# A change to a kernel

A Trainium2 kernel in raw Bass. Each change is traced through the code before it is run; then its result is given, and at the end why.

## The inputs

From the reference program:

~~~python
D_MODEL = 1024
BATCH = 1
SEQ = 256
DEPTH = 2
DEC_BATCH = 8
DEC_SEQ = 8
PAST_LEN = 2048
PAGE_SIZE = 128
BRANCH_W = D_MODEL
N_BRANCH = 3
D_FF = ((8 * D_MODEL // 3 + 127) // 128) * 128
CHUNK = 128
EPS = 1e-6
RET_HEADS = 8
RET_DK = BRANCH_W // RET_HEADS
RET_DV = BRANCH_W // RET_HEADS
RET_GN_EPS = 1e-5
ROPE_BASE = 10000.0
SSM_HEADDIM = 64
SSM_HEADS = BRANCH_W // SSM_HEADDIM
SSM_GROUPS = 2
SSM_STATE = 128
CONV_W = 4
CONV_DIM = BRANCH_W + 2 * SSM_GROUPS * SSM_STATE
RWKV_HEADDIM = 64
RWKV_HEADS = BRANCH_W // RWKV_HEADDIM
LORA_W = 64
LORA_A = 64
LORA_G = 128
RWKV_PROJ = 3 * BRANCH_W + LORA_W + LORA_A + LORA_G
RWKV_GN_EPS = 64e-5
N_MEM = 256
X_HEADS = 4
X_HEAD_DIM = D_MODEL // X_HEADS
RET_PROJ = 4 * BRANCH_W
SSM_PROJ = BRANCH_W + CONV_DIM + SSM_HEADS
GATE_PROJ = N_BRANCH * D_MODEL
PROJ = RET_PROJ + SSM_PROJ + RWKV_PROJ + GATE_PROJ
PROJ_SPLITS = [RET_PROJ, RET_PROJ + SSM_PROJ, RET_PROJ + SSM_PROJ + RWKV_PROJ]
~~~

The reference program's inputs, by name, type and shape:

~~~text
x_prompt: float32 [1, 256, 1024]
x_sample: float32 [8, 8, 1024]
mem_prompt: float32 [1, 256, 1024]
state_ret: float32 [2, 8, 8, 128, 128]
state_ssm: float32 [2, 8, 16, 64, 128]
state_conv: float32 [2, 8, 3, 1536]
state_rwkv: float32 [2, 8, 16, 64, 64]
state_shift: float32 [2, 8, 1, 3328]
cache_mem_k: float32 [2, 8, 256, 4, 256]
cache_mem_v: float32 [2, 8, 256, 4, 256]
ffa_norm: float32 [2, 1024]
ffa_w1: float32 [2, 1024, 2816]
ffa_w3: float32 [2, 1024, 2816]
ffa_w2: float32 [2, 2816, 1024]
mix_norm: float32 [2, 1024]
w_in: float32 [2, 1024, 13072]
ssm_conv_w: float32 [2, 4, 1536]
ssm_conv_b: float32 [2, 1536]
ssm_dt_bias: float32 [2, 16]
ssm_a_log: float32 [2, 16]
ssm_d: float32 [2, 16]
ssm_norm: float32 [2, 1024]
rwkv_mu: float32 [2, 3328]
rwkv_w0: float32 [2, 1024]
rwkv_w_w2: float32 [2, 64, 1024]
rwkv_a0: float32 [2, 1024]
rwkv_w_a2: float32 [2, 64, 1024]
rwkv_w_g2: float32 [2, 128, 1024]
rwkv_k_k: float32 [2, 1024]
rwkv_k_a: float32 [2, 1024]
rwkv_r_k: float32 [2, 16, 64]
rwkv_lnx_g: float32 [2, 1024]
rwkv_lnx_b: float32 [2, 1024]
w_branch: float32 [2, 3, 1024, 1024]
w_out: float32 [2, 1024, 1024]
xattn_norm: float32 [2, 1024]
mem_norm: float32 [2, 1024]
xattn_wq: float32 [2, 1024, 1024]
xattn_wk: float32 [2, 1024, 1024]
xattn_wv: float32 [2, 1024, 1024]
xattn_wo: float32 [2, 1024, 1024]
ffb_norm: float32 [2, 1024]
ffb_w1: float32 [2, 1024, 2816]
ffb_w3: float32 [2, 1024, 2816]
ffb_w2: float32 [2, 2816, 1024]
final_norm: float32 [1024]
~~~

## The kernel

This version passes the check below. Parts that the changes do not touch are left out, as marked.

~~~python
from contextlib import ExitStack, nullcontext
import math
import numpy as np
import concourse.bass as bass
from concourse import mybir
from concourse.alu_op_type import AluOpType as ALU
F32, F32R = mybir.dt.float32, mybir.dt.float32r
ACT = mybir.ActivationFunctionType
AX_X = mybir.AxisListType.X
P = 128
D = 1024
KT = D // P
L = 2
TP = 256
NS, SL = 8, 8
T = TP + NS * SL
DFF = 2816
FT = DFF // P
EPS, RET_EPS, RWKV_EPS = 1e-6, 1e-5, 64e-5
PAST = 2048
NMEM = 256
# ... lines 22 to 29 left out
RING = 4
# ... lines 31 to 40 left out
SEGS = [("ffa13", 2 * FT), ("ffa2", FT), ("pad2", 2), ("rwkv", RT), ("pad3", 2), ("fill_rwkv", 20), ("ssm", 1 + CB), ("pad", 3),
# ... lines 42 to 44 left out
BASE = {}
_n = 0
for _s, _c in SEGS:
    BASE[_s] = _n
# ... lines 49 to 51 left out
AHEAD = 2
SPLIT = []
# ... lines 54 to 60 left out
RANK = {_p: _i for _i, _p in enumerate(SPLIT)}
# ... lines 62 to 67 left out
def constants():
# ... lines 69 to 101 left out
    r = np.ones(T)
# ... lines 103 to 105 left out
    r = np.ones(T)
# ... lines 107 to 133 left out
class Marks:
    def __init__(self, sem, names):
        self.sem = sem
        self.value = {n: i + 1 for i, n in enumerate(names)}
        self.hits = 0
        assert len(self.value) == len(names)
    def hit(self, name):
        self.hits += 1
        assert self.value[name] == self.hits, (name, self.value[name], self.hits)
        return self.hits
class Engine:
# ... lines 145 to 150 left out
    def mark(self, ins, marks, name):
        value = marks.hit(name)
        ins.then_inc(marks.sem, 1)
        self.eng.wait_ge(marks.sem, value)
    def wait(self, marks, name):
        self.eng.wait_ge(marks.sem, marks.value[name])
    def restart(self):
        self.eng.sem_clear(self.own)
        self.n = 0
NORMS = ["ffa", "mix", "mem", "xattn", "ffb"]
SUMS = ["mix", "mem", "xattn", "ffb"]
# ... lines 162 to 168 stand in the diff
TBS = [(0, 128), (128, 128), (256, 64)]
def two_ahead(first, then, n):
    return [(first, 0), (first, 1)] + [s for b in range(n) for s in ((then, b), (first, b + 2)) if s[1] < n]
def levels_of(c):
    return list(range(1, (SLEVELS if c == NCH else LEVELS) + 1))
# ... lines 174 to 204 left out
def ssd_steps(engine):
# ... lines 206 to 224 left out
    if engine == "A":
        out += ["z", "sq", "root"]
# ... lines 227 to 262 left out
def build(nc, ins, outs):
    with ExitStack() as ctx:
        def sem(name):
            return ctx.enter_context(nc.semaphore(name))
# ... lines 267 to 282 left out
        mp = ctx.enter_context(nc.psum_tensor("mixer_banks", [P, 4, 512], F32))
# ... lines 284 to 304 left out
        def K(name, lo=0, hi=P):
            a, n = CONST[name]
            return const[lo:hi, a:a + n]
# ... lines 308 to 327 left out
        nsq = R(KT, T)
# ... lines 329 to 339 left out
        mem = R(KT, NMEM)
        msq = R(KT, NMEM)
        R = Region(0, 6 * KT * T)
        aq, ao, xsq = R(KT, T), R(KT, T), R(KT, T)
# ... lines 344 to 399 left out
        seg, sco = R(2, 4, P), R(2, 4, P)
# ... lines 401 to 430 left out
        chunk_done, psum_free = sem("chunk_done"), sem("psum_free")
# ... lines 432 to 440 left out
               [("par_here", 1), ("shift_here", 1), ("conv_here", 1), ("lora_here", 1), ("rwkv_states_here", NS), ("ssd_states_here", NS),
                ("ret_states_here", NS), ("rettab_here", 1), ("mem_here", 1), *((f"{kv}_here{b}", 1) for kv in "kv" for b in range(NS)),
                ("shift_stored", 1), ("x_stored", 1), ("x_back", 1), ("ssd_stored", 1), ("ssd_back", 1), ("z_back", 1), ("vg_back", 1), ("gates_back", 2), ("stored", SAVES)]}
        def arrived(eng, layer, name, count=None):
# ... lines 445 to 451 stand in the diff
        all_marks = []
        def marks(name, items):
# ... lines 454 to 460 stand in the diff
        low_here = marks("low_parts", [(t, part) for t in PAIRS for part in PARTS])
        lora_mm, lora_act = marks("lora_products", list(range(KT))), marks("lora_sigmoids", ["in"] + list(range(KT)))
        pre_v = marks("prep_vector", ["c", ("kkmax", 0), ("kkmax", 1), "rk", "mixed", "bonus", "done"])
        pre_a = marks("prep_scalar", [("squares", 0), ("squares", 1), "e", "e3", "norms"])
        pre_p = marks("prep_sums", [("kkss", 0), ("kkss", 1), "rks"])
        rw = {e: marks(f"rwkv_{n}", rwkv_steps(e)) for e, n in (("P", "products"), ("V", "vector"), ("A", "copies"))}
        hn = ["rw", "ret"]
        hn_p = marks("headnorm_sums", [(t, k) for t in hn for k in ("mean", "var")])
        hn_a = marks("headnorm_scalar", [("rw", "sq"), ("rw", "root"), ("ret", "sq"), ("ret", "logs"), ("ret", "root")])
        hn_v = marks("headnorm_vector", [("rw", "centred"), ("rw", "tail"), ("rw", "done"), ("ret", "centred"), ("ret", "done")])
        cv_v = marks("conv_filtered", list(range(CB)))
        cv_first = marks("conv_first_tap", list(range(CB)))
        cv_a = marks("conv_silu", list(range(CB)))
        ss = {e: marks(f"ssd_{n}", ssd_steps(e)) for e, n in (("P", "products"), ("V", "vector"), ("A", "scalar"))}
        rt = {e: marks(f"ret_{n}", ret_steps(e)) for e, n in (("P", "products"), ("V", "vector"), ("A", "scalar"))}
        gate_open = marks("gate_sigmoids", [0, 1, 2])
        at = {e: marks(f"att_{n}", att_steps(e)) for e, n in (("P", "products"), ("V", "vector"), ("A", "scalar"))}
        layer_sems = ([chunk_done, psum_free, weights_high, weights_split, high_used, gated, acts_high, acts_low, squared, own_act, own_dve] + w_here + [blocks_zeroed, rw_saved] + fill_stored
                      + [m.sem for m in all_marks])
        evacuated = {s: RING + BASE[s] + c for s, c in SEGS}
        def splits(eng, split_chunk, start, count, work, unit=RING, step=1, at_=0):
            def turn(i, c, whole):
                for d in range(step):
                    if d == at_:
                        work(i, c)
                    if whole or start + c + AHEAD + d in RANK:
                        split_chunk(i, unit, start + c + AHEAD + d)
            n = (count - AHEAD) // unit
# ... lines 489 to 492 left out
            for c in range(max(n, 0) * unit, count, step):
# ... lines 494 to 500 left out
        def low_free(eng, i, unit, pos):
            if not isinstance(i, int):
                eng.wait_ge(chunk_done, i * unit + (pos - AHEAD + 1))
            elif RANK[pos] >= AHEAD:
                eng.wait_ge(chunk_done, SPLIT[RANK[pos] - AHEAD] + 1)
        block = ctx.enter_context(nc.Block())
        @block.sync
        def _(sp):
            sp.dma_start(x, ins["x"]).then_inc(x_here, 16)
            sp.dma_start(const[:], ins["const"]).then_inc(x_here, 16)
            def load(layer, slot, src, at, wait):
                if wait is not None:
                    sp.wait_ge(chunk_done, wait)
                n = src.shape[-1]
                sp.dma_start(ring[:, slot, 0:n], src[layer, at]).then_inc(w_here[slot], 16)
# ... lines 516 to 518 left out
            with sp.Fori(0, L) as layer:
                at8 = at2 = 0
                filled = []
                for name, count in SEGS:
                    src, at0 = (ins["w2"], at2) if name in ("ffa2", "ffb2") else (ins["w"], at8)
                    b = BASE[name]
                    if name in RAW:
                        for c in range(b, b + count):
                            sp.wait_ge(chunk_done, c - RING + 1)
# ... lines 528 to 563 left out
        def _(pool):
            def save(dst, src):
                pool.dma_start(dst, src).then_inc(dma["stored"][0], 16)
                return 1
            def weights(i, unit, pos):
                slot = RANK[pos] % AHEAD
                pool.wait_ge(weights_high, i * unit + (RANK[pos] + 1))
                low_free(pool, i, unit, pos)
                nc.gpsimd.tensor_tensor(w_low[:, slot], ring[:, pos % RING, 0:D], w_high[:, slot].bitcast(F32),
                                        ALU.subtract).then_inc(weights_split, 1)
# ... lines 574 to 579 left out
            with pool.Fori(0, L) as l:
# ... lines 581 to 583 left out
                pool.wait_ge(psum_free, evacuated["ffa2"])
                first_weights("rwkv")
                pool.memset(bd, 0.0).then_inc(blocks_zeroed, 1)
                pool.wait_ge(n_full.sem, n_full.value[("mix", PARTS[-1])])
# ... lines 588 to 594 left out
                pool.wait_ge(pre_v.sem, pre_v.value["mixed"])
                pool.dma_start(outs["shift"][l], sh_out).then_inc(dma["shift_stored"][0], 16)
                fill("fill_rwkv", AHEAD + 2, PREP_FILLS + AHEAD)
                for g in GROUPS:
                    pool.wait_ge(rw["V"].sem, rw["V"].value[(NCH - 1, "done", g)])
# ... lines 600 to 603 left out
                pool.wait_ge(rw["V"].sem, rw["V"].value[("updated", KT - 1)])
# ... lines 605 to 614 left out
                pool.wait_ge(hn_v.sem, hn_v.value[("rw", "done")])
# ... lines 616 to 618 left out
                pool.wait_ge(cv_first.sem, cv_first.value[CB - 1])
# ... lines 620 to 624 left out
                pool.wait_ge(ss["V"].sem, ss["V"].value[(1, "state")])
                n += save(outs["p_ssm"][l], sst)
                for t, b in enumerate(IN_PAIRS):
                    if t == NS // 2:
                        pool.wait_ge(ss["V"].sem, ss["V"].value["done"])
                        pool.dma_start(outs["ssd"], rb).then_inc(dma["ssd_stored"][0], 16)
                    pool.wait_ge(ss["V"].sem, ss["V"].value[("updated", t)])
# ... lines 632 to 639 left out
                pool.wait_ge(rt["V"].sem, rt["V"].value[(1, 1, "out")])
                n += save(outs["p_ret"][l], Sp)
                for j in range(4):
                    if j == 1:
                        for s in range(STAGES):
                            pool.wait_ge(fill_stored[s], 16 * (FILLED // STAGES))
                        pool.wait_ge(hn_v.sem, hn_v.value[("ret", "done")])
# ... lines 647 to 650 left out
                    pool.wait_ge(rt["V"].sem, rt["V"].value[("update", j)])
# ... lines 652 to 656 left out
                pool.dma_start(mem, ins["mem"]).then_inc(dma["mem_here"][0], 16)
# ... lines 658 to 661 left out
                pool.wait_ge(psum_free, evacuated["rwkv_out"])
# ... lines 663 to 666 left out
                pool.wait_ge(psum_free, evacuated["memk"])
                n += save(outs["mk"][l], kT)
                pool.wait_ge(psum_free, evacuated["memv"])
                n += save(outs["mv"][l], vf)
                pool.wait_ge(low_here.sem, low_here.value[("xattn", PARTS[-1])])
# ... lines 672 to 674 left out
                pool.wait_ge(at["P"].sem, at["P"].value[("v", 1)])
                load_k(3)
                load_v(3)
                pool.wait_ge(psum_free, evacuated["xq"])
                load_k(4)
                load_v(4)
                for b in (6, 7):
                    pool.wait_ge(at["P"].sem, at["P"].value[("s", 2 * NX + b - 6)])
                    load_k(b)
                for b in (5, 6, 7):
                    pool.wait_ge(at["P"].sem, at["P"].value[("o", 2 * NX + b - 5)])
# ... lines 686 to 693 left out
        def _(pe):
            mm, tr = nc.tensor.matmul, nc.tensor.transpose
            def projection(seg, n=T, tag=None):
                b, count = BASE[seg], dict(SEGS)[seg]
                def chunk(s, c, first):
                    pe.wait_ge(weights_high, c + (RANK[b] + 1))
                    pe.wait_ge(psum_free, c + (b + 1))
                    slot, dst = (RANK[b] + s) % AHEAD, gp[:, s, 0:n]
                    w = lambda k: slice(k * P, (k + 1) * P)
                    if first is True and tag:
                        for k in range(KT):
                            if k % 2 == 0:
                                need(high_here, (tag, k // 2))
                            mm(dst, w_high[:, slot, w(k)], in_high[:, k, 0:n], start=(k == 0), stop=False)
                        pe.wait_ge(weights_split, c + (RANK[b] + 1))
                        for k in range(KT - 1):
                            mm(dst, w_low[:, slot, w(k)], in_high[:, k, 0:n], start=False, stop=False)
                        for k in range(KT):
                            if k % 2 == 0:
                                need(low_here, (tag, k // 2))
                            ins_ = mm(dst, w_high[:, slot, w(k)], in_low[:, k, 0:n], start=False, stop=False)
                        ins_.then_inc(high_used, 1)
                        ins_ = mm(dst, w_low[:, slot, w(KT - 1)], in_high[:, KT - 1, 0:n], start=False, stop=True)
                    else:
                        for k in range(KT):
                            mm(dst, w_high[:, slot, w(k)], in_high[:, k, 0:n], start=(k == 0), stop=False)
                            mm(dst, w_high[:, slot, w(k)], in_low[:, k, 0:n], start=False, stop=False)
                        pe.wait_ge(weights_split, c + (RANK[b] + 1))
                        for k in range(KT):
                            ins_ = mm(dst, w_low[:, slot, w(k)], in_high[:, k, 0:n], start=False, stop=(k == KT - 1))
# ... lines 724 to 736 stand in the diff
                        if LORA_AFTER <= c < LORA_AFTER + KT:
                            lora(c - LORA_AFTER)
                        if c in (15, 17):
                            key_norms((c - 15) // 2)
                    return
                with pe.Fori(0, count // RING) as i:
                    for s in range(RING):
# ... lines 744 to 758 stand in the diff
                    pos = BASE[seg] + c
                    pe.wait_ge(weights_high, RANK[pos] + 1)
                    if seg == "fill_ssd" or c >= PREP_FILLS:
                        pe.wait_ge(psum_free, RING + pos)
                    elif c < 2:
                        pe.wait_ge(psum_free, RING + BASE["rwkv"] + RT - 2)
                    else:
                        pe.wait_ge(psum_free, RING + pos - 1)
                    slot, dst = RANK[pos] % AHEAD, fill_bank(seg, c)
# ... lines 768 to 771 left out
                    pe.wait_ge(weights_split, RANK[pos] + 1)
# ... lines 773 to 777 left out
                    ins_.then_inc(chunk_done, 1)
                filled[seg] += count
            def fill_evacuated(seg):
                pe.wait_ge(psum_free, RING + BASE[seg] + filled[seg])
            def second_ff(seg):
                b, g0 = BASE[seg], gate_base[seg]
                for c in range(FT):
                    pe.wait_ge(weights_high, RANK[b] + c + 1)
                    slot = (RANK[b] + c) % AHEAD
                    here = [(j, *divmod(c * KT + j, FT)) for j in range(KT)]
# ... lines 788 to 795 left out
                    pe.wait_ge(weights_split, RANK[b] + c + 1)
                    for j, i, k in here:
                        dst, w = gp[:, i % RING, 0:T], slice(j * P, (j + 1) * P)
                        ins_ = mm(dst, w_low[:, slot, w], act_high[:, k], start=False, stop=(k == FT - 1))
# ... lines 800 to 819 stand in the diff
            def need(m, name):
                pe.wait_ge(m.sem, m.value[name])
            def lora(i):
                if i == 0:
# ... lines 824 to 830 left out
                hit(mm(bank(2)[:, 0:T], lora_w[:, 1, c], gd, start=True, stop=True), lora_mm, i)
            def key_norms(half):
                need(pre_a, ("squares", half))
                if half:
# ... lines 835 to 837 left out
                for q in range(4):
                    ins_ = mm(bank(q)[:, 0:T], K("bones"), E3[:, 4 * half + q], start=True, stop=True)
                hit(ins_, pre_p, ("kkss", half))
            def tile_sums(marks_, name, table, src):
                for k in range(5):
                    ins_ = mm(bank(k), table, flat(src)[:, 512 * k:512 * k + 512], start=True, stop=True)
                hit(ins_, marks_, name)
            def gate_chunks(start, end):
                for c in range(start, end):
                    pos = BASE["gates"] + c
                    pe.wait_ge(weights_high, RANK[pos] + 1)
                    pe.wait_ge(psum_free, RING + (pos - 2 if c >= 3 else BASE["gates"]))
                    slot, dst = RANK[pos] % AHEAD, gate_bank(c)
# ... lines 851 to 854 left out
                    pe.wait_ge(weights_split, RANK[pos] + 1)
# ... lines 856 to 860 left out
                    ins_.then_inc(chunk_done, 1)
            def rwkv():
# ... lines 863 to 870 left out
                def heads(dst, w, src, start=True, stop=True):
                    for hh in range(2):
                        r_ = head_rows(hh)
                        ins_ = mm(dst[r_], w[r_], src[r_], start=start, stop=stop)
                    return ins_
                def crossed(dst, w, src):
                    for hh in range(2):
                        r_ = head_rows(hh)
                        ins_ = mm(dst[head_rows(1 - hh)], w[r_], src[r_], start=True, stop=True)
# ... lines 880 to 998 left out
            def ssd():
                V, A, M = ss["V"], ss["A"], ss["P"]
                def turn(tb):
# ... lines 1002 to 1012 left out
                    for g in range(2):
                        at_ = (2 + g) * P
# ... lines 1015 to 1080 left out
                for tb, (c0, n) in enumerate(TBS):
                    for q in range(1, 4):
                        at_ = (4 * tb + q) * 16
# ... lines 1084 to 1119 left out
            def retention():
                V, A, M = rt["V"], rt["A"], rt["P"]
                pe.wait_ge(psum_free, evacuated["ret"])
# ... lines 1123 to 1200 left out
                need(hn_a, ("ret", "sq"))
                tile_sums(hn_p, ("ret", "var"), K("ones"), hsq)
# ... lines 1203 to 1207 left out
            def attention():
                V, A, M = at["V"], at["A"], at["P"]
                pe.wait_ge(psum_free, evacuated["xq"])
                def run(name, u):
# ... lines 1212 to 1223 left out
                    if name == "s":
# ... lines 1225 to 1228 left out
                        if kind == "p":
                            for k in range(2):
                                ins_ = mm(bank(u % 2)[:, 0:NMEM], aq[:, 2 * hd + k, a * P:(a + 1) * P], kT[:, 2 * hd + k],
                                          start=(k == 0), stop=(k == 1))
                        else:
                            arrived(pe, layer, f"k_here{a}")
                            t0_ = TP + 32 * (a // 4)
                            for hd_ in range(NX):
                                for k in range(2):
                                    ins_ = mm(bank(u % 2)[32 * hd_:32 * hd_ + 32, 0:NMEM], aq[:, 2 * hd_ + k, t0_:t0_ + 32],
# ... lines 1239 to 1246 left out
                    if name == "o":
# ... lines 1248 to 1256 left out
                        else:
                            arrived(pe, layer, f"v_here{a}")
                            for hd_ in range(NX):
                                rows = slice(32 * hd_, 32 * hd_ + 32)
                                for m in range(2):
                                    ins_ = mm(bank(6 + a // 4)[rows, 0:NMEM], probT[:, u % 2, m, rows],
                                              vc[a][:, m, hd_ * NMEM:(hd_ + 1) * NMEM],
                                              start=(a % 4 == 0 and m == 0), stop=(a % 4 == 3 and m == 1),
                                              tile_position=(0, 32 * hd_), skip_group_check=True)
                    hit(ins_, M, (name, u))
                for name, u in att_steps("P"):
# ... lines 1268 to 1277 stand in the diff
                second_ff("ffa2")
                projection("rwkv", tag="mix")
                rwkv()
                projection("ssm")
                pe.wait_ge(psum_free, evacuated["ssm"])
                pe.sem_inc(chunk_done, 3)
                ssd()
                projection("ret")
                retention()
# ... lines 1287 to 1300 stand in the diff
                layer_end(pe, layer)
        @block.scalar
        def _(act_):
            A_ = Engine(act_, own_act)
            f = nc.scalar.activation
            def need(m, name):
                act_.wait_ge(m.sem, m.value[name])
# ... lines 1308 to 1310 left out
            def weights(i, unit, pos):
                s, slot = pos % RING, RANK[pos] % AHEAD
                act_.wait_ge(w_here[s], i * (16 * unit // RING) + 16 * (pos // RING + 1))
                if RANK[pos] >= AHEAD:
                    act_.wait_ge(high_used, i * unit + (RANK[pos] - AHEAD + 1))
                f(w_high[:, slot], ring[:, s, 0:D], ACT.Copy).then_inc(weights_high, 1)
            def first_weights(seg):
                for c in range(AHEAD):
                    weights(0, RING, BASE[seg] + c)
            def stream(seg, work=lambda i, c: None, step=1):
                splits(act_, weights, BASE[seg], dict(SEGS)[seg], work, RING, step)
            def high_parts(tag, src, full=None):
                if tag != "ffa":
                    act_.wait_ge(chunk_done, BASE[PAIRS[tag]])
                for part in PARTS:
                    if full is not None:
                        need(full, (tag, part))
                    g = slice(2 * part, 2 * part + 2)
                    A_.mark(f(in_high[:, g, 0:src.shape[-1]], src[:, g], ACT.Copy), high_here, (tag, part))
            def norm(tag):
                nc.scalar.preload_act_table_set("natural_log_exp_and_others")
                if tag == "ffa":
                    act_.wait_ge(layer_sums, layer + 1)
# ... lines 1334 to 1342 stand in the diff
                    act_.wait_ge(chunk_done, i * RING + (b + c + 1))
                    f(sil[:, c // 2 % 2, :], gp[:, c % RING, 0:T], ACT.Silu).then_inc(gated, 1)
                    weights(i, RING, b + c + AHEAD)
                    weights(i, RING, b + c + AHEAD + 1)
                    act_.wait_ge(psum_free, i * RING + (RING + b + c + 2))
                    f(act_high[:, i * 2 + c // 2, :], act[:, i * 2 + c // 2, :], ACT.Copy).then_inc(acts_high, 1)
                n = 2 * FT // RING - 1
                with act_.Fori(0, n) as i:
                    for c in range(0, RING, 2):
                        silu(i, c)
                for c in range(n * RING, 2 * FT, 2):
                    silu(0, c)
                act_.wait_ge(gated, g0 + FT)
                second = {"ffa13": "ffa2", "ffb13": "ffb2"}[seg]
                for c in range(FT):
                    if c + AHEAD < FT:
                        weights(0, RING, BASE[second] + c + AHEAD)
                    for i in range(KT):
# ... lines 1361 to 1367 stand in the diff
                    i, pos = FILLS[seg] + c, BASE[seg] + c
                    act_.wait_ge(chunk_done, pos + 1)
                    if i >= STAGES:
                        act_.wait_ge(fill_stored[i % STAGES], 16 * (i // STAGES))
                    f(stage[:, i % STAGES], fill_bank(seg, c), ACT.Copy).then_inc(psum_free, 1)
                    weights(0, RING, pos + AHEAD)
                filled[seg] += count
            def rwkv_columns():
                b = BASE["rwkv"]
# ... lines 1377 to 1383 left out
                def keys(i):
                    act_.wait_ge(psum_free, RING + b + 3 + i)
                    A_(f(Bt[:, i], kk_[:, i], ACT.Copy, scale=PR("k_k", i)))
                    square = f(E3[:, i], kk_[:, i], ACT.Square, scale=PR("k_k", i))
                    A_.mark(square, pre_a, ("squares", i // 4)) if i % 4 == 3 else A_(square)
                for c in range(RT):
                    if c == 2:
                        act_.wait_ge(psum_free, RING + b + 2)
# ... lines 1392 to 1411 left out
                    weights(0, RING, SPLIT[RANK[b] + c + AHEAD])
            def gate_weights(c):
                weights(0, RING, BASE["gates"] + c)
            def gate_copy(c):
                act_.wait_ge(chunk_done, BASE["gates"] + c + 1)
# ... lines 1417 to 1419 left out
            def rw_headnorm(sq, root, eps):
                need(hn_v, ("rw", "centred"))
                A_.mark(f(sq, hsrc["rw"], ACT.Square), hn_a, ("rw", "sq"))
# ... lines 1423 to 1431 left out
            def ret_headnorm(sq, root, eps):
# ... lines 1433 to 1452 left out
            def rwkv():
                fill("fill_rwkv", PREP_FILLS - 4)
                need(pre_v, "done")
                act_.wait_ge(blocks_zeroed, 1)
# ... lines 1457 to 1487 left out
            def ssm_columns():
# ... lines 1489 to 1496 left out
                act_.wait_ge(rw_saved, 1)
# ... lines 1498 to 1501 left out
                for c in range(1 + CB):
                    if AHEAD <= c < 1 + CB - AHEAD:
                        weights(0, RING, b + c + AHEAD)
                    act_.wait_ge(chunk_done, b + c + 1)
# ... lines 1506 to 1508 left out
                    else:
                        i = c - 1
                        if i >= 4:
                            act_.wait_ge(cv_a.sem, cv_a.value[i - 4])
# ... lines 1513 to 1529 left out
                act_.wait_ge(psum_free, evacuated["ssm"])
                silus(1 + CB)
                nc.scalar.preload_act_table_set("exp_and_others")
            def ssd():
# ... lines 1534 to 1557 left out
                A_.mark(f(z, xc[:, 0:8], ACT.Square), A, "sq")
# ... lines 1559 to 1561 left out
            def retention():
                V, A, M = rt["V"], rt["A"], rt["P"]
                arrived(act_, layer, "vg_back")
                act_.wait_ge(psum_free, evacuated["ret"])
# ... lines 1566 to 1573 left out
            def attention():
                V, A, M = at["V"], at["A"], at["P"]
                for name, u in att_steps("A"):
# ... lines 1577 to 1580 left out
                    if name == "exp":
# ... lines 1582 to 1584 left out
                        A_.mark(f(prob[:, u % 2], bank(u % 2)[:, 0:NMEM], ACT.Exp, bias=amax[:, u:u + 1], scale=XSCALE,
# ... lines 1586 to 1592 left out
            act_.wait_ge(x_here, 32)
            for part in PARTS:
                f(nsq[:, 2 * part:2 * part + 2], x[:, 2 * part:2 * part + 2], ACT.Square).then_inc(first_squares, 1)
            with act_.Fori(0, L) as layer:
                norm("ffa")
                weights(0, RING, BASE["ffa13"])
                high_parts("ffa", h, n_full)
                weights(0, RING, BASE["ffa13"] + 1)
                silus("ffa13")
                norm("mix")
                high_parts("mix", h, n_full)
# ... lines 1604 to 1607 left out
                stream("ret")
# ... lines 1609 to 1612 left out
                stream("ret_out")
                arrived(act_, layer, "ssd_back")
                high_parts("ssd", rb_back)
                arrived(act_, layer, "gates_back")
                gate(1)
                stream("ssd_out")
                gate(2)
                arrived(act_, layer, "mem_here")
                A_.mark(f(msq, mem, ACT.Square), n_sq, "mem")
                high_parts("rwkv", rc)
                stream("rwkv_out")
                act_.wait_ge(psum_free, evacuated["rwkv_out"])
# ... lines 1625 to 1634 stand in the diff
                stream("memv")
                high_parts("xattn", xh, n_full)
                stream("xq")
                attention()
# ... lines 1639 to 1647 stand in the diff
                act_.wait_ge(psum_free, evacuated["ffb2"])
                layer_end(act_, layer)
                A_.n = 0
            act_.wait_ge(layer_sums, L + 1)
            f(nroot, mp[:, 0, 0:T], ACT.Ln, bias=K("eps")[:, 0:1], scale=1.0 / D).then_inc(final_root, 1)
            act_.wait_ge(final_root, 1)
            f(ninv, nroot, ACT.Exp, scale=-0.5).then_inc(final_inv, 1)
        @block.vector
        def _(dve):
# ... lines 1657 to 1659 left out
            def need(m, name):
                dve.wait_ge(m.sem, m.value[name])
            def scale_all(dst, src, gain, inv, marked=None, m=None):
                for k in range(KT):
                    ins_ = stt(dst[:, k, :], src[:, k, :], PR(gain, k), inv, ALU.mult, ALU.mult)
# ... lines 1665 to 1669 left out
            def weights(i, unit, pos):
                slot = RANK[pos] % AHEAD
                dve.wait_ge(weights_high, i * unit + (RANK[pos] + 1))
                low_free(dve, i, unit, pos)
                tt(w_low[:, slot], ring[:, pos % RING, 0:D], w_high[:, slot].bitcast(F32), ALU.subtract).then_inc(weights_split, 1)
            def first_weights(seg):
                for c in range(AHEAD):
                    weights(0, RING, BASE[seg] + c)
            def low_parts(tag, src):
                for part in PARTS:
                    g = slice(2 * part, 2 * part + 2)
                    need(high_here, (tag, part))
                    n = src.shape[-1]
                    V_.mark(tt(in_low[:, g, 0:n], src[:, g], in_high[:, g, 0:n].bitcast(F32), ALU.subtract), low_here, (tag, part))
            def normed(tag, src, dst, inv):
                need(n_root, tag)
                for part in PARTS:
                    for k in (2 * part, 2 * part + 1):
                        ins_ = stt(dst[:, k, :], src[:, k, :], PR(tag + "_norm", k), inv, ALU.mult, ALU.mult)
                    V_.mark(ins_, n_full, (tag, part))
            def evacuate(seg, body, step=1, count=None, start=0, split_chunk=weights):
                b = BASE[seg] + start
                count = dict(SEGS)[seg] if count is None else count
                V_.restart()
                def work(i, c):
                    dve.wait_ge(chunk_done, i * RING + (b + c + step))
                    body((b + c) % RING, i * (RING // step) + c // step).then_inc(psum_free, step)
                    if not isinstance(i, int) and c + step == RING:
                        V_.restart()
                if seg in RAW:
                    with dve.Fori(0, count // RING) as i:
                        for c in range(0, RING, step):
                            work(i, c)
                else:
                    splits(dve, split_chunk, b, count, work, RING, step, step - 1)
                dve.wait_ge(psum_free, RING + b + count)
            def gated_product(seg):
                b, g0 = BASE[seg], gate_base[seg]
                def product(i, c):
                    j = c // 2 % 2
                    weights(i, RING, b + c + AHEAD)
                    dve.wait_ge(chunk_done, i * RING + (b + c + 2))
# ... lines 1712 to 1714 left out
                    weights(i, RING, b + c + AHEAD + 1)
                    dve.wait_ge(acts_high, i * 2 + (g0 + c // 2 + 1))
                    tt(act_low[:, i * 2 + c // 2, :], a, act_high[:, i * 2 + c // 2, :].bitcast(F32), ALU.subtract).then_inc(acts_low, 1)
                n = 2 * FT // RING - 1
# ... lines 1719 to 1721 left out
                for c in range(n * RING, 2 * FT, 2):
                    product(0, c)
                dve.wait_ge(psum_free, evacuated[seg])
            def second_ff(seg):
                b = BASE[seg]
                V_.restart()
                for c in range(FT):
                    if c + AHEAD < FT:
                        weights(0, RING, b + c + AHEAD)
                    for i in range(KT):
                        if (FT * i + FT - 1) // KT == c:
# ... lines 1733 to 1739 stand in the diff
                return lambda s, i: ts(dst[:, i, :], gp[:, s, 0:n], 1.0, None, ALU.mult)
            def rotate(s, i):
                cur, dst, swapped = gp[:, s, 0:T], qkvg[:, i, :], turned[:, s % 2]
                V_(tt(swapped[0:64], cur[64:128], K("sin", 64, 128), ALU.mult))
                V_(tt(swapped[64:128], cur[0:64], K("sin", 0, 64), ALU.mult))
# ... lines 1745 to 1755 left out
            def rwkv_columns():
                b = BASE["rwkv"]
                V_.restart()
                for c in range(RT):
                    dve.wait_ge(chunk_done, b + c + 1)
# ... lines 1761 to 1770 left out
            def centre(tag, src, n):
                need(hn_p, (tag, "mean"))
                (b0, b1), (v0, v1) = sum_spans(), spans(src)
                V_(stt(v0, b0, -1.0 / n, v0, ALU.mult, ALU.add))
                V_.mark(stt(v1, b1, -1.0 / n, v1, ALU.mult, ALU.add), hn_v, (tag, "centred"))
            def prepare_rwkv(c):
                (b0, b1), (r0_, r1_), (v0, v1) = sum_spans(), spans(rr), spans(vv)
                if c in (16, 18):
                    half = (c - 16) // 2
                    need(pre_p, ("kkss", half))
                    V_.mark(ts(E3[:, 4 * half:4 * half + 4], mp[:, 0:4, 0:T], 1e-24, None, ALU.max), pre_v, ("kkmax", half))
                if c == 16:
                    need(pre_a, ("squares", 1))
# ... lines 1784 to 1970 left out
            def ssm_columns():
# ... lines 1972 to 1977 left out
                dve.wait_ge(psum_free, RING + BASE["ssm"] + 1)
# ... lines 1979 to 2101 left out
            def retention():
# ... lines 2103 to 2163 left out
                def updated(j):
                    need(M, ("update", j))
                    for h in range(2):
                        s2 = Sr[:, j + 4 * h].rearrange("p a b -> p (a b)").rearrange("p (a b) -> p a b", b=512)
                        ins_ = tt(s2, s2, mp[:, 2 * h:2 * h + 2, :], ALU.add)
# ... lines 2169 to 2177 left out
                low = lambda c: weights(0, RING, BASE["gates"] + c)
# ... lines 2179 to 2207 left out
            def attention():
                V, A, M = at["V"], at["A"], at["P"]
                for name, u in att_steps("V"):
                    kind, a, hd = UNITS[u]
                    if name == "max":
                        need(M, ("s", u))
                        V_(nc.vector.reduce_max(amax[:, u:u + 1], bank(u % 2)[:, 0:NMEM], AX_X))
# ... lines 2215 to 2221 left out
                    if name == "ot":
                        need(M, ("o", u))
                        V_.mark(copy(otok[:, a // 4], bank(6 + a // 4)[:, 0:NMEM]), V, ("ot", u))
# ... lines 2225 to 2228 left out
                    if name == "o" and kind == "s":
                        need(M, ("turn", u))
                        t0_ = TP + 32 * (a // 4)
                        for d in range(2):
                            ins_ = copy(ao[:, d:8:2, t0_:t0_ + 32],
# ... lines 2234 to 2239 stand in the diff
                normed("ffa", x, h, ninv)
                weights(0, RING, BASE["ffa13"])
                low_parts("ffa", h)
                weights(0, RING, BASE["ffa13"] + 1)
                V_(ts(omu[:], par[:, PF["mu"][0]:PF["mu"][0] + RT], -1.0, 1.0, ALU.mult, ALU.add))
                V_(ts(one_less[:], par[:, PF["k_a"][0]:PF["k_a"][0] + KT], -1.0, 1.0, ALU.mult, ALU.add))
                gated_product("ffa13")
                second_ff("ffa2")
                normed("mix", x, h, ninv)
                low_parts("mix", h)
# ... lines 2250 to 2254 left out
                dve.wait_ge(psum_free, evacuated["ssm"])
                dve.sem_inc(psum_free, 3)
                ssd()
                dve.wait_ge(weights_split, RANK[BASE["ret"]] + AHEAD)
                evacuate("ret", rotate)
                arrived(dve, layer, "ssd_stored")
                retention()
# ... lines 2262 to 2272 stand in the diff
                evacuate("memv", to(vf, NMEM))
                low_parts("xattn", xh)
# ... lines 2275 to 2281 stand in the diff
                second_ff("ffb2")
                layer_end(dve, layer)
                V_.n = 0
            dve.wait_ge(final_inv, 1)
            scale_all(h, x, "final_norm", ninv).then_inc(final_done, 1)
# ... lines 2287 to 2295 left out
def kernel(**inputs):
# ... lines 2297 to 2310 left out
    eight = lambda w: _chunks(w).reshape(L, KT, P, FT, P).transpose(0, 1, 3, 2, 4).reshape(
        L, FT, KT, P, P).transpose(0, 1, 3, 2, 4).reshape(L, FT, P, D)
    col = lambda a: np.swapaxes(a.reshape(L, -1, P), 1, 2)
    par = np.zeros((L, P, NPF), np.float32)
    for name in ("ffa_norm", "mix_norm", "xattn_norm", "ffb_norm", "mem_norm", "ssm_norm", "k_k", "k_a", "r_k",
                 "lnx_g", "lnx_b", "w0", "a0", "mu", "conv_w", "conv_b", "final_norm", "ssm_d"):
        a, n = PF[name]
        src = {"final_norm": lambda: np.tile(g["final_norm"][None], (L, 1)),
               "ssm_d": lambda: np.repeat(g["ssm_d"], 64, axis=1),
               "conv_w": lambda: g["ssm_conv_w"].reshape(L, -1), "conv_b": lambda: g["ssm_conv_b"]}
        v = src[name]() if name in src else (g[name] if name in g else g["rwkv_" + name]).reshape(L, -1)
# ... lines 2322 to 2325 left out
    arrays = {
# ... lines 2327 to 2338 left out
        "mem": _tiles(g["mem_prompt"][0].T),
        "kc": _tiles(t_(g["cache_mem_k"].reshape(L, NS, NMEM, D), 0, 1, 3, 2)),
        "vc": t_(g["cache_mem_v"].reshape(L, NS, 2, P, D), 0, 1, 3, 2, 4),
    }
    shapes = {"x": (P, KT, T), "ssd": (P, KT, T), "fill": (P, FILLED, T),
              "y": (P, KT, T), "shift": (L, P, RT, NS + 1), "p_rwkv": (L, P, KT, C64), "s_rwkv": (L, NS, P, KT, C64),
              "p_conv": (L, P, CB, 3), "s_conv": (L, P, CB, NS, 3), "p_ssm": (L, P, D), "s_ssm": (L, NS, P, D),
              "p_ret": (L, P, KT, P), "s_ret": (L, NS, P, KT, P), "mk": (L, P, KT, NMEM), "mv": (L, P, KT, NMEM)}
    nc = bacc.Bacc("TRN2", target_bir_lowering=False, num_devices=1)
    arrays = {"in_" + k: np.ascontiguousarray(v) for k, v in arrays.items()}
    ins = {k[3:]: nc.dram_tensor(k, v.shape, F32, kind="ExternalInput").ap() for k, v in arrays.items()}
# ... lines 2350 to 2366 left out
~~~

## The check

Each version is built for the chip and then run in the instruction-level simulator with its race detector on. The run must end, and the outputs must be finite and agree with the reference within bounds. A version can fail by a data race, a semaphore race, a deadlock, NaN or inf, wrong values, a read of memory that it has not written, or a refusal by the build. The simulator fills memory that was never written with NaN and refuses most reads of bytes that still belong to an earlier tile.

## Change 1, to the kernel above

~~~diff
--- before.py
+++ after.py
@@ -162,7 +162,8 @@
 PAIRS = {"ffa": "ffa13", "mix": "rwkv", "ret": "ret_out", "ssd": "ssd_out", "rwkv": "rwkv_out", "out": "out",
          "mem": "memk", "xattn": "xq", "xo": "xo", "ffb": "ffb13"}
 PARTS = range(4)
-SQUARED = {"ffa2": 0, "xo": KT, "ffb2": 2 * KT}
+SQUARED = {"ffa2": 0, "out": KT, "xo": 2 * KT, "ffb2": 3 * KT}
+ADDED = {"ffa2": "mix", "out": "xattn", "xo": "ffb", "ffb2": "next"}
 GROUPS = (0, 1)
 SAMPLES = list(range(NS))
 IN_PAIRS = [0, 4, 1, 5, 2, 6, 3, 7]
@@ -445,7 +446,7 @@
             s, whole = dma[name]
             eng.wait_ge(s, layer * whole + (whole if count is None else 16 * count))
             eng.sem_inc(waits_taken, 1)
-        squared, first_squares, layer_sums = sem("squared"), sem("first_squares"), sem("layer_sums")
+        squared, first_squares, first_added, layer_sums = sem("squared"), sem("first_squares"), sem("first_added"), sem("layer_sums")
         final_root, final_inv, final_done = (sem(f"final_{n}") for n in ("root", "inv", "done"))
         layer_done, next_layer, sp_own, final_out = (sem("layer_done"), sem("next_layer"), sem("sp_own"),
                                                      sem("final_out"))
@@ -454,7 +455,8 @@
             m = Marks(sem(name), items)
             all_marks.append(m)
             return m
-        n_sq, n_sum = marks("norm_squares", ["mem", "xattn"]), marks("norm_sums", SUMS)
+        n_sq, n_sum = marks("norm_squares", ["mem"]), marks("norm_sums", SUMS)
+        n_add = marks("squares_added", ["mix", "mem", "xattn", "ffb", "next"])
         n_root = marks("norm_roots", NORMS)
         n_full = marks("normed", [(t, part) for t in NORMS for part in PARTS])
         high_here = marks("high_parts", [(t, part) for t in PAIRS for part in PARTS])
@@ -724,13 +726,6 @@
                             if k == 0:
                                 ins_.then_inc(high_used, 1)
                     ins_.then_inc(chunk_done, 3 if seg == "rwkv" and first == "last" else 1)
-                    if seg in SQUARED and c:
-                        square_sum(seg, c - 1)
-                if seg in SQUARED:
-                    for c in range(count):
-                        chunk(c % RING, c, c == 0)
-                    last_square_sum(seg)
-                    return
                 if seg == "rwkv":
                     for c in range(count):
                         chunk(c % RING, c, "last" if c == count - 1 else c == 0)
@@ -744,15 +739,15 @@
                         chunk(s, i * RING + s, s == 0)
                 for c in range(count - count % RING, count):
                     chunk(c % RING, c, False)
-            def square_sum(seg, i):
-                pe.wait_ge(squared, SQUARED[seg] + i + 1)
-                return mm(mp[:, 0, 0:T], K("ones"), nsq[:, i], start=(i == 0), stop=(i == KT - 1))
-            def last_square_sum(seg):
-                ins_ = square_sum(seg, KT - 1)
+            def square_sums(seg, sq):
+                need(n_add, ADDED[seg])
+                mm(mp[:, 0, 0:T], K("ones"), sq[:, 0], start=True, stop=False)
+                pe.wait_ge(squared, SQUARED[seg] + KT)
+                ins_ = mm(mp[:, 0, 0:T], K("ones"), sq[:, KT - 1], start=False, stop=True)
                 if seg == "ffb2":
                     ins_.then_inc(layer_sums, 1)
                 else:
-                    hit(ins_, n_sum, {"ffa2": "mix", "xo": "ffb"}[seg])
+                    hit(ins_, n_sum, ADDED[seg])
             filled = dict.fromkeys(FILLS, 0)
             def fill(seg, count):
                 for c in range(filled[seg], filled[seg] + count):
@@ -800,20 +795,7 @@
                         if j == 0:
                             ins_.then_inc(high_used, 1)
                     ins_.then_inc(chunk_done, 3 if c == FT - 1 and seg == "ffa2" else 1)
-                    for i in range(KT - 1):
-                        if (FT * i + FT - 1) // KT == c - 1:
-                            square_sum(seg, i)
-                last_square_sum(seg)
-            def sums(marks_, name, table, src, n=T, waits=(), at_=0):
-                for m, v in waits:
-                    pe.wait_ge(m, v)
-                for k in range(KT):
-                    ins_ = mm(mp[:, at_, 0:n], table, src(k), start=(k == 0), stop=(k == KT - 1))
-                ins_.then_inc(marks_.sem, 1)
-                marks_.hit(name)
-            def norm(tag, sq, n=T):
-                sums(n_sum, tag, K("ones"), lambda k: sq[:, k, :], n, [(n_sq.sem, n_sq.value[tag])],
-                     1 if tag == "mem" else 0)
+                square_sums(seg, nsq)
             def hit(ins_, m, name):
                 ins_.then_inc(m.sem, 1)
                 m.hit(name)
@@ -1268,10 +1250,9 @@
                     run(name, u)
                 need(V, ("o", len(UNITS) - 1))
             pe.wait_ge(x_here, 32)
-            for k in range(KT):
-                pe.wait_ge(first_squares, k // 2 + 1)
-                ins_ = mm(mp[:, 0, 0:T], K("ones"), nsq[:, k, :], start=(k == 0), stop=(k == KT - 1))
-            ins_.then_inc(layer_sums, 1)
+            pe.wait_ge(first_added, 1)
+            mm(mp[:, 0, 0:T], K("ones"), nsq[:, 0], start=True, stop=False)
+            mm(mp[:, 0, 0:T], K("ones"), nsq[:, 1], start=False, stop=True).then_inc(layer_sums, 1)
             with pe.Fori(0, L) as layer:
                 projection("ffa13", tag="ffa")
                 pe.wait_ge(psum_free, evacuated["ffa13"])
@@ -1287,14 +1268,16 @@
                 projection("ret_out", tag="ret")
                 projection("ssd_out", tag="ssd")
                 projection("rwkv_out", tag="rwkv")
-                norm("mem", msq, NMEM)
+                need(n_add, "mem")
+                hit(mm(mp[:, 1, 0:NMEM], K("ones"), msq[:, 0], start=True, stop=True), n_sum, "mem")
                 projection("out", tag="out")
                 projection("memk", NMEM, "mem")
-                norm("xattn", xsq)
+                square_sums("out", xsq)
                 projection("memv", NMEM)
                 projection("xq", tag="xattn")
                 attention()
                 projection("xo", tag="xo")
+                square_sums("xo", nsq)
                 projection("ffb13", tag="ffb")
                 pe.wait_ge(psum_free, evacuated["ffb13"])
                 second_ff("ffb2")
@@ -1334,9 +1317,13 @@
                 else:
                     need(n_sum, tag)
                 rsqrt(nroot, mp[:, 0, 0:T], ninv, n_root, tag)
-            def square(seg, i, evacuations):
+            def square(seg, sq, i, evacuations):
                 act_.wait_ge(psum_free, RING + BASE[seg] + evacuations)
-                f(nsq[:, i], x[:, i], ACT.Square).then_inc(squared, 1)
+                f(sq[:, i], x[:, i], ACT.Square).then_inc(squared, 1)
+            def squares(seg, sq):
+                for c in range(KT):
+                    weights(0, RING, SPLIT[RANK[BASE[seg]] + c + AHEAD])
+                    square(seg, sq, c, c + 1)
             def silus(seg):
                 b, g0 = BASE[seg], gate_base[seg]
                 def silu(i, c):
@@ -1361,7 +1348,7 @@
                         if (FT * i + FT - 1) // KT == c:
                             if i == KT - 1 and seg == "ffa13":
                                 first_weights("rwkv")
-                            square(second, i, 2 * (i + 1) if i < KT - 1 else FT + (2 if seg == "ffa13" else 0))
+                            square(second, nsq, i, 2 * (i + 1) if i < KT - 1 else FT + (2 if seg == "ffa13" else 0))
             filled = dict.fromkeys(FILLS, 0)
             def fill(seg, count):
                 for c in range(filled[seg], filled[seg] + count):
@@ -1625,10 +1612,8 @@
                 high_parts("out", merged)
                 need(n_sum, "mem")
                 rsqrt(mroot, mp[:, 1, 0:NMEM], minv, n_root, "mem")
-                stream("out")
+                squares("out", xsq)
                 high_parts("mem", mem, n_full)
-                act_.wait_ge(psum_free, evacuated["out"])
-                A_.mark(f(xsq, x, ACT.Square), n_sq, "xattn")
                 stream("memk")
                 need(n_sum, "xattn")
                 rsqrt(xroot, mp[:, 0, 0:T], xinv, n_root, "xattn")
@@ -1639,9 +1624,7 @@
                 need(at["V"], ("o", len(UNITS) - 1))
                 high_parts("xo", ao)
                 arrived(act_, layer, "stored", SAVES)
-                for c in range(KT):
-                    weights(0, RING, BASE["xo"] + c + AHEAD)
-                    square("xo", c, c + 1)
+                squares("xo", nsq)
                 norm("ffb")
                 high_parts("ffb", h, n_full)
                 silus("ffb13")
@@ -1733,7 +1716,28 @@
                             dve.wait_ge(chunk_done, b + c + 1)
                             rest = 0 if i < KT - 1 else FT - 2 * KT + (2 if seg == "ffa2" else 0)
                             into_x(0.5)(i % RING, i).then_inc(psum_free, 2 + rest)
+                        if 0 < i < KT - 1 and (FT * i + FT - 1) // KT == c - 1:
+                            add_square(seg, nsq, i)
                 dve.wait_ge(psum_free, evacuated[seg])
+            def add_square(seg, sq, i):
+                dve.wait_ge(squared, SQUARED[seg] + i + 1)
+                ins_ = tt(sq[:, 0], sq[:, 0], sq[:, i], ALU.add)
+                if i < KT - 2:
+                    V_(ins_)
+                else:
+                    V_.mark(ins_, n_add, ADDED[seg])
+            def evacuate_squared(seg, sq):
+                b = BASE[seg]
+                for c in range(KT):
+                    dve.wait_ge(chunk_done, b + c + 1)
+                    into_x(1.0)((b + c) % RING, c).then_inc(psum_free, 1)
+                    weights(0, RING, SPLIT[RANK[b] + c + AHEAD])
+                    if c > 1:
+                        add_square(seg, sq, c - 1)
+                dve.wait_ge(psum_free, evacuated[seg])
+            def halve(v, n):
+                half = n // 2
+                return tt(v[:, 0:half], v[:, 0:half], v[:, half:n], ALU.add)
             def into_x(scale):
                 return lambda s, i: stt(x[:, i, :], gp[:, s, 0:T], scale, x[:, i, :], ALU.mult, ALU.add)
             def to(dst, n=T):
@@ -2234,6 +2238,10 @@
                                         bank(4 + a // 4)[:, d * P:(d + 1) * P].rearrange("p (a b) -> p a b", b=32))
                             V_(ins_) if d == 0 else V_.mark(ins_, V, ("o", u))
             dve.wait_ge(x_here, 32)
+            for part in range(1, 4):
+                dve.wait_ge(first_squares, part + 1)
+                ins_ = tt(nsq[:, 0:2], nsq[:, 0:2], nsq[:, 2 * part:2 * part + 2], ALU.add)
+                V_(ins_) if part < 3 else ins_.then_inc(first_added, 1)
             with dve.Fori(0, L) as layer:
                 dve.sem_inc(psum_free, RING)
                 arrived(dve, layer, "par_here")
@@ -2262,11 +2270,16 @@
                 for j, (tag, name, src) in enumerate((("ret", "ret_out", ra), ("ssd", "ssd_out", rb_back), ("rwkv", "rwkv_out", rc))):
                     low_parts(tag, src)
                     need(gate_open, j)
+                    if name == "rwkv_out":
+                        need(n_sq, "mem")
+                        V_(halve(msq, 8))
+                        V_(halve(msq, 4))
+                        V_.mark(halve(msq, 2), n_add, "mem")
                     evacuate(name, merge_branch(j))
                 low_parts("out", merged)
                 normed("mem", mem, mem, minv)
                 arrived(dve, layer, "x_back")
-                evacuate("out", into_x(1.0))
+                evacuate_squared("out", xsq)
                 low_parts("mem", mem)
                 evacuate("memk", to(kT, NMEM))
                 normed("xattn", x, xh, xinv)
@@ -2275,7 +2288,7 @@
                 evacuate("xq", to(aq))
                 attention()
                 low_parts("xo", ao)
-                evacuate("xo", into_x(1.0))
+                evacuate_squared("xo", nsq)
                 normed("ffb", x, h, ninv)
                 low_parts("ffb", h)
                 gated_product("ffb13")
~~~

### Trace

1. Hunks, in order.
 - `SQUARED` gains "out" (offsets 0, 8, 16, 24). `ADDED` maps segments to mark names.
 - New semaphore `first_added`. `n_sq` keeps only "mem". New marks `n_add`: mix, mem, xattn, ffb, next.
 - PE `projection`: the unrolled branch for `SQUARED` segments goes, so "xo" takes the `Fori` path.
 - PE `square_sums`: two matmuls into `mp[:, 0]`. `sums` and `norm` are removed.
 - PE prologue: waits `first_added`, then two matmuls. "mem" becomes one matmul into `mp[:, 1]`.
 - ACT: `square` takes a buffer. `squares` interleaves weights and squares for "out" (`xsq`) and "xo" (`nsq`).
 - DVE: `add_square`, `evacuate_squared`, `halve`; a prologue loop before `Fori`; three halvings of `msq` before the rwkv_out evacuation.

2. Counts on `squared`. ACT order is ffa2, out, xo, ffb2, eight increments each: 1–8, 9–16, 17–24, 25–32. `add_square` waits for `SQUARED[seg] + i + 1`, and PE waits for `SQUARED[seg] + KT`. These fit, and `squared` is in `layer_sems`.

3. Does `second_ff` on DVE add each tile once? With FT=22, `(FT * i + FT - 1) // KT` is 2, 5, 8, 10, 13, 16, 19, 21 for i=0..7. The adds for i=1..6 fall at c = 6, 9, 11, 14, 17, 20, all below 22. The i=6 add marks `n_add`. Tile 0 then holds tiles 0 to 6, and PE adds tile 7. The sum is complete.

4. Mark order. `n_add` on DVE: mix (ffa2), mem (halvings), xattn (out), ffb (xo), next (ffb2), matching the list. `n_sum` on PE: mix, mem, xattn, ffb. The `hit` assertions hold.

5. `evacuate_squared` against `squares`, could they block each other? At c=2 DVE evacuates tile 2, prepares split c+2, then waits for square 1. ACT reaches square 1 after the weights for chunk 3, which need `high_used` from chunk 1, already evacuated. Square 1 waits `psum_free` for evacuation 1, already done. At c=7 the add of i=6 needs square 6, whose evacuation is also past. No cycle.

6. Do the positions from `SPLIT[RANK[b] + c + AHEAD]` differ from b+c+2? The old xo loop used `BASE["xo"] + c + AHEAD` directly. After "out", ACT goes straight to `stream("memk")` with no printed `first_weights`, so the old stream reached memk's first two chunks. The positions agree.

7. "xo" in `Fori`: `chunk(s, i * RING + s, s == 0)` gives slots `(RANK[b] + s) % 2` and banks s, equal to the old `c % RING` over two trips. The `need` waits repeat at i=1 on values already reached. Closed.

8. `xsq` is now written during the "out" projection. The first write waits for evacuation 0, hence for chunk 0, which on PE needs every `high_here` and `low_here` part of "out"; the reads of `merged` for that projection are over. Other occupants of that range stand in omitted lines, so nothing is claimed about them.

9. `msq` halvings: `need(n_sq, "mem")` orders them after the ACT square. Widths 8 to 4 to 2 to 1 use disjoint halves apart from the exact in-place output, with `V_` between. PE waits `n_add` "mem". Closed.

10. DVE prologue. Part 1 waits `first_squares` ≥ 2, part 2 ≥ 3, part 3 ≥ 4. The first two adds go through `V_(ins_)`; the third increments `first_added`. Tiles 0 and 1 then hold all eight, and PE sums both. Data is right.

11. What do the two `V_` calls leave behind? `restart` clears `self.own` and sets `self.n = 0` together, so an `Engine` keeps a count in Python beside its semaphore. The body of `__call__` is omitted; its evident form, given `restart`, is n+1, increment `own`, wait `own` ≥ n. After the prologue n = 2 and own = 2. Before the change DVE entered `with dve.Fori(0, L) as layer:` with no printed `V_` call in front of it.

12. Is n reset before the first `V_` in the loop body? The body is emitted once: `Marks.hit` permits each name once, and `layer` is a register. The body begins with `sem_inc(psum_free, RING)`, `arrived`, `normed("ffa", ...)`, `weights`, `low_parts`, `weights`. `normed` and `low_parts` use only `V_.mark`, which touches the mark's semaphore and not `own`. No `restart` stands there. The next line is `V_(ts(omu[:], ...))`, so its emitted wait is own ≥ 3, and `one_less` waits own ≥ 4.

13. Layer 0: own is 2 on entry, `omu` makes it 3, `one_less` 4. Both waits pass. Later `V_.restart()` in `second_ff` clears both, so the rest of the layer is consistent.

14. Layer 1: what is own on entry? `own_dve` is listed in `layer_sems`. Those semaphores must return to zero per layer, since waits such as `squared` ≥ 8 carry no layer offset and `psum_free` is reseeded by `sem_inc(psum_free, RING)`. The closing `V_.n = 0` states the same contract: count zero with semaphore zero at the layer edge. So own is 0, `omu` raises it to 1, and the fixed wait asks for 3. The only later increment from this engine sits behind that wait. DVE stops. That `V_.n = 0` runs after the body is emitted and cannot alter the wait.

15. Consequence: `gated_product("ffa13")` never starts in layer 1. PE soon waits for `psum_free` and ACT for `acts_high` or `psum_free`; nothing advances. ACT has no such residue: its prologue squares use plain `then_inc`, not `A_`.

16. Weighing. The sums, marks, weight order and in-place adds check out. The one fault is the unreset `V_` count carried from the prologue into the loop body. It is met on every schedule, at the second layer's `omu`. The omitted `Engine` call and `layer_end` bodies are a reservation, and the surrounding lines fix their meaning. Expected result: layer 0 runs, then the kernel hangs.

Verdict before the run: it deadlocks (chance of passing: 7 in 100).

### Result

The version deadlocked.

~~~text
DeadlockException: Deadlock detected!
simulate(): machine quiescent with 22 timeline(s) still parked — deadlock:
  Core 0: DVE waits for an instruction of its own.
  The program has branches, so an instruction said to be still to come may never run.
  Core 0: DVE is stuck at I-12201 (TensorScalarPtr, kernel.py:2253): own_dve (Sem111) is 1 and must be >= 3. DVE I-12199 (TensorSca
~~~

## Trying a fix

Step 14 found it: with the prologue's two `V_` calls counted, `omu` emits a wait for 3. The message's "1" is `own_dve` in layer 1, "3" that wait, seemingly carried by I-12201 at `one_less` (line 2253). The cut remainder adds nothing needed. Clearing count and semaphore before the loop repairs it.

~~~diff
--- before.py
+++ after.py
@@ -2243,4 +2243,5 @@
                 ins_ = tt(nsq[:, 0:2], nsq[:, 0:2], nsq[:, 2 * part:2 * part + 2], ALU.add)
                 V_(ins_) if part < 3 else ins_.then_inc(first_added, 1)
+            V_.restart()
             with dve.Fori(0, L) as layer:
                 dve.sem_inc(psum_free, RING)
~~~

`V_.restart()` makes both layers enter with count 0 and `own_dve` 0, so `omu` waits for 1 and `one_less` for 2. Both prologue increments are likely already awaited by `V_`, and the third add signals `first_added` instead, so the clear should race with nothing. The remaining risk is a fault hidden behind layer 1, chiefly the earlier writes to `xsq`, whose neighbours in memory stand in left-out lines. A pass is likely. Chance of passing: 80 in 100.

The patched version passed the check.

The run confirms that clearing count and semaphore together before the loop lets both layers end with correct outputs; the patched version was not run on a chip. The patch cures the fault and keeps every part of the change. That `V_` already waits for both increments is a guess at left-out lines. `V_.restart()` just before the `V_` call on `omu` is another place (not run).

## Why change 1 failed

A wait value fixed at build must fit the semaphore's start on every trip. The rule comes from the code: the body is emitted once, and the Python count has no part in later trips. Before the change no printed `V_` call stood ahead of the loop, so count and semaphore both entered at zero. A chip would hang too: the Trainium skill's page "Debugging Trainium Hangs" lists unsatisfiable semaphore waits as a cause of hangs (not run).

The trace in hindsight. The forecast was right, and step 14 decided it on the counts of steps 11 to 13. Step 15 slips on a side point: by the printed waits PE stops at `weights_split` for chunk 2 of ffa13, since `psum_free` already stands at `RING`, and ACT raises `acts_high` and does not wait for it, so it stops at `psum_free`. The outcome is the same.

Steps 11 and 14 rested on the left-out `Engine` call and `layer_end`; the first result bears both out, since the value it shows fits a reset between layers and a count that did not start at zero. The patched version keeps the parts that steps 2 to 9 cleared, so its pass supports them in the simulator; step 8's open point about other occupants of the `xsq` range raised no fault there. The trace named no second fault, and none showed.

To carry over. When code is added before a hardware loop whose body is emitted once, check whether it advances a build-time counter that the body turns into wait values, and compare those values with the semaphore at the start of the first trip and of every later one.
